# A change to a kernel

A Trainium2 kernel in raw Bass. Each change is traced through the code before it is run; then its result is given, and at the end why.

## The inputs

From the reference program:

~~~python
D_MODEL = 1024
BATCH = 1
SEQ = 512
DEPTH = 1
N_META = 16
CHUNK = 128
PAD = CHUNK - N_META
RET_HEADS = 4
RET_DK = D_MODEL // RET_HEADS
RET_DV = 2 * RET_DK
SB_HEADS = D_MODEL // 64
SB_DH = 64
D_FF = -(-8 * D_MODEL // (3 * 256)) * 256
ROPE_BASE = 10000.0
NORM_EPS = 1e-6
GN_EPS = 1e-5
PROJ_SPLIT = (
    RET_HEADS * RET_DK,
    RET_HEADS * RET_DK,
    RET_HEADS * RET_DV,
    RET_HEADS * RET_DV,
    SB_HEADS * SB_DH,
    SB_HEADS * SB_DH,
    SB_HEADS * SB_DH,
    D_MODEL,
    D_MODEL,
)
PROJ_WIDTH = sum(PROJ_SPLIT)
HEAD_DIM = 64
MIX_WIDTH = D_MODEL
W_A = MIX_WIDTH // 2
W_B = MIX_WIDTH - W_A
N_HEADS_A = W_A // HEAD_DIM
N_HEADS_B = W_B // HEAD_DIM
CONV_A_WIDTH = 3
CONV_B_WIDTH = 31
IN_PROJ_WIDTH = 3 * W_A + 2 * W_B
D_FF_2 = ((8 * D_MODEL // 3 + 255) // 256) * 256
RMS_EPS = 1e-6
LN_EPS = 1e-5
_drawn_inputs = setup_inputs
def setup_inputs(seed=0):
    out = dict(first_inputs(seed))
    for name, value in second_inputs(seed + 1).items():
        if name != "x":
            out[name + "_2"] = value
    return out
def setup_inputs(seed=0):
    import zlib
    import numpy as np
    out = dict(_drawn_inputs(seed))
    spreads = {}
    factors = {'norm_mix_post': 2.669,
     'norm_ffn_pre': 2.716,
     'norm_ffn_post': 12.965,
     'conv_b_bias_2': 43.416,
     'ln_b_gain_2': 155.24,
     'ln_b_bias_2': 200.0,
     'pre_mix_norm_2': 4.566,
     'post_mix_norm_2': 15.38,
     'pre_ffn_norm_2': 3.675,
     'post_ffn_norm_2': 17.784,
     'meta_tokens_2': 2.678}
    for name, (base, spread) in spreads.items():
        noise = np.random.default_rng([zlib.crc32(name.encode()), seed]).standard_normal(out[name].shape)
        drawn = base * np.exp(spread * noise) if base else spread * noise
        out[name] = __import__('jax').numpy.asarray(drawn.astype(out[name].dtype))
    for name, factor in factors.items():
        out[name] = (out[name] * factor).astype(out[name].dtype)
    return out
~~~

## The kernel

This version passes the check below. Parts that the changes do not touch are left out, as marked.

~~~python
from contextlib import ExitStack
import numpy as np
import concourse.bass as bass
from concourse import mybir
F32 = mybir.dt.float32
F32R = mybir.dt.float32r
ACT = mybir.ActivationFunctionType
ALU = mybir.AluOpType
P = 128
D = 1024
DT = D // P
SEQ = 512
META = 16
FULL = META + SEQ
HALF = FULL // 2
X_PITCH = 576
MROWS = 4 * META
UNIT = 2048
RET_HEADS, RET_DK, RET_DV = 4, 256, 512
QUADS = 4
SB_DH = 64
D_FF = 2816
FF_PAIRS = D_FF // 256
WA = WB = 512
CT = WA // P
# ... lines 26 to 29 left out
KEY_LEN = [SEQ - P * b for b in range(BLOCKS)]
PACKED = sum(KEY_LEN)
KEY_BANK = [0, 1, 2, 2]
KEY_COL = [0, 0, 0, 256]
# ... lines 34 to 37 left out
def plan():
# ... lines 39 to 63 left out
    for name, kinds in phases:
        start[name] = (u, s)
        u += len(kinds)
        s += sum(STRIPS[k] for k in kinds)
    return start, u, s
# ... lines 69 to 74 stand in the diff
    def __init__(self, phase, i=0, per_u=0, per_s=0, depth=2, first=0):
        assert per_u % 2 == 0 and per_s % depth == 0
        self.depth = depth
        self.first = first
        self.phase = phase
        self.u0, self.s0 = START[phase]
        self.i, self.per_u, self.per_s = i, per_u, per_s
    def unit(self, j):
        return self.u0 + j - self.per_u * self.first + self.per_u * self.i
    def ring(self, j):
        return (self.u0 + j) % 2
    def loads(self, j):
        return (self.u0 + j) // 2 + 1 - (self.per_u // 2) * self.first + (self.per_u // 2) * self.i
    def strip(self, j):
        return self.s0 + j - self.per_s * self.first + self.per_s * self.i
    def four(self):
        assert self.s0 % 4 == 0
        return Place(self.phase, self.i, self.per_u, self.per_s, 4, self.first)
    def eight(self):
        return Place(self.phase, self.i, self.per_u, self.per_s, 8, self.first)
    def bank(self, j):
        if self.depth == 8:
            return (j + 4) % 8
        return (self.s0 + j) % self.depth * max(1, 4 // self.depth)
class Steps:
    def __init__(self, sem, names):
        self.sem, self.names, self.n = sem, list(names), 0
        self.index = {x: k for k, x in enumerate(self.names)}
        assert len(self.index) == len(self.names)
    def at(self, name, i=0):
        return self.index[name] + 1 + len(self.names) * i
# ... lines 106 to 110 left out
def build(nc, units, xfm, meta2, consts, dec, vecs, out):
# ... lines 112 to 114 left out
    def sem(name):
        return ctx.enter_context(nc.semaphore(name))
    X_buf = sb("X_hi", [P, DT, X_PITCH], F32R, align=256)
    X_hi = X_buf[:, :, X_PITCH - FULL:]
    XM = X_buf[:, :, 0:MROWS]
    X_lo = sb("X_lo", [P, DT, X_PITCH], F32R, align=256)[:, :, X_PITCH - FULL:]
    acc = sb("acc", [P, DT, SEQ])
    w_raw = [sb(f"w_raw{n}", [P, UNIT]) for n in range(2)]
    w_hi = [sb(f"w_hi{n}", [P, UNIT], F32R) for n in range(2)]
    w_lo = [sb(f"w_lo{n}", [P, UNIT], F32R) for n in range(2)]
    ones = sb("ones", [P, P])
    vec = sb("vec", [P, VEC_COLS])
    psum = ctx.enter_context(nc.psum_tensor("psum", [P, 8, 512], F32))
# ... lines 128 to 190 left out
    std = sb("std", [P, FULL])
    sq = sb("sq", [P, 2, FULL])
    normed = sb("normed", [P, 2, FULL])
    sq_sum = normed[:, 0, 0:SEQ]
    meta2_f = sb("meta2_f", [P, DT, META])
    ffns = ExitStack()
    M_hi = sb("M_hi", [P, 2, 2, SEQ], F32R, ffns, 2048)
    M_lo = sb("M_lo", [P, 2, 2, SEQ], F32R, ffns, 2048)
# ... lines 199 to 202 left out
    first_hi = [M_hi[:, :, :, :].rearrange("p a b c -> p (a b c)"), sb("first_hi", [P, UNIT], F32R, ffns)[:, :]]
    first_lo = [M_lo[:, :, :, :].rearrange("p a b c -> p (a b c)"), sb("first_lo", [P, UNIT], F32R, ffns)[:, :]]
# ... lines 205 to 223 left out
    strip_done = sem("strip_done")
    strip_free = sem("strip_free")
# ... lines 226 to 228 left out
    x_loaded = sem("x_loaded")
# ... lines 230 to 232 left out
    stored = sem("stored")
    sq_done = sem("sq_done")
    sq_added = sem("sq_added")
    std_ready = sem("std_ready")
    norm_scaled = sem("norm_scaled")
# ... lines 238 to 243 stand in the diff
    mk_dve = Steps(sem("mk_dve"), ["m_sp", "m_lo", "am_lo"])
    mk_pe = Steps(sem("mk_pe"), ["m_scores", "m_rows", "y_meta"])
    y_out = sem("y_out")
    y_hi_ready = sem("y_hi_ready")
# ... lines 248 to 274 left out
    f_dve = Steps(sem("f_dve"), ["act0", "act1", "prod", "M_lo"])
# ... lines 276 to 288 left out
    y2_ready = sem("y2_ready")
    conv_step = sem("conv_step")
    def place_of(u, ring):
        for phase in ("ffn0", "ffn0_2"):
# ... lines 293 to 298 left out
    def ring3(u_hi_or_lo, kind):
        k, c = {"P": (8, 256), "R": (4, 512), "D": (2, 1024)}[kind]
        return u_hi_or_lo[:, :].rearrange("p (k c) -> p k c", k=k, c=c)
# ... lines 302 to 311 left out
    def as_f32(ap):
        return ap.bitcast(F32)
    def scaled(n):
        return DT * (n - (n > 2) - (n > 6))
    def g_col(name, k):
        o = VEC[name] + k
        return vec[:, o:o + 1]
# ... lines 319 to 327 left out
    def _(sync):
# ... lines 329 to 351 left out
        def loads(first, last, less=0):
# ... lines 353 to 368 left out
        loads(START["head_last"][0] + 2, START["ffn0"][0] - 2)
        sync.wait_ge(m_split_lo, DT)
        sync.dma_start(h[:, :, :].rearrange("p a b -> p (a b)"), xfm).then_inc(x_loaded, 16)
        sync.dma_start(meta2_f[:, :, :].rearrange("p a b -> p (a b)"), meta2).then_inc(x_loaded, 16)
# ... lines 373 to 383 stand in the diff
        pool.wait_ge(x_lo_ready, DT)
        for r in range(2):
            other = slice(SB_DH * (1 - r), SB_DH * (2 - r))
            for n, x in enumerate((K_hi, K_lo)):
                if r or n:
                    pool.wait_ge(keys_padded, 2 * r + n)
                nc.gpsimd.memset(as_f32(x[other, :, r, :]), 0.0).then_inc(keys_padded, 1)
        for n, x in enumerate((VM_hi[MROWS:P, :, :], VM_lo[MROWS:P, :, :], m_hi[MROWS:P, :], m_lo[MROWS:P, :])):
            pool.wait_ge(keys_padded, 4 + n)
            nc.gpsimd.memset(as_f32(x), 0.0).then_inc(keys_padded, 1)
        pool.wait_ge(keys_padded, 8)
        pool.wait_ge(cmat_ready, 1)
        nc.gpsimd.memset(acc[:, :, :], 0.0).then_inc(memset_done, 1)
        pool.wait_ge(strip_free, START["head0"][1])
        nc.gpsimd.memset(ret[:, :, :], 0.0).then_inc(ret_zero, 1)
        for x in (RVM_hi, RVM_lo, SM_hi, SM_lo):
            nc.gpsimd.memset(as_f32(x[:, :]), 0.0).then_inc(ret_zero, 1)
# ... lines 401 to 409 left out
    def _(pe):
        def mm3(dst, w2, x2, first, last, sig=None):
            nc.tensor.matmul(dst, w2[0], x2[0], start=first, stop=False, skip_group_check=True)
            nc.tensor.matmul(dst, w2[0], x2[1], start=False, stop=False, skip_group_check=True)
            m = nc.tensor.matmul(dst, w2[1], x2[0], start=False, stop=last, skip_group_check=True)
            if sig:
                m.then_inc(*sig)
        def weights_ready(at, j):
            u = at.unit(j)
            if added(u):
                pe.wait_ge(w_hi_ready, u + 1)
                pe.wait_ge(*lo_added(u))
            else:
                pe.wait_ge(w_lo_ready, u + 1 - (N_ADDED if at.u0 + j >= ADDED[1] else 0))
        def take(at, s, after_wide=None):
            if after_wide is not None and after_wide < 3:
                pe.wait_ge(strip_free, at.strip(s) - (1, 2, 2)[after_wide])
            elif not (type(at.strip(s)) is int and at.strip(s) < at.depth):
                pe.wait_ge(strip_free, at.strip(s) + 1 - at.depth)
        def unit(at, j, s, kind, width, x, cs=None, ready=None, after_wide=False, together=2):
            weights_ready(at, j)
            w = [ring3(r[at.ring(j)], kind) for r in (w_hi, w_lo)]
            tiles = {"P": 8, "R": 4, "D": 2}[kind]
# ... lines 433 to 446 left out
        def counted(sem, before):
            return lambda k: (sem, before + k + 1)
        def from_x(k, a, b):
            return X_hi[:, k, a:b], X_lo[:, k, a:b]
        def seq_of(hi, lo):
            return lambda k, a, b: (hi[:, k, a - META:b - META], lo[:, k, a - META:b - META])
        def sums(n, width, ks=range(DT)):
            if n and ks[0] == 0:
                pe.wait_ge(std_ready, 2 * n - 1)
            halves = [(0, HALF), (HALF, FULL)] if width == FULL else [(0, SEQ)]
            for k in ks:
                pe.wait_ge(sq_done, DT * n + k + 1)
                for hf, (a, b) in enumerate(halves):
                    m = nc.tensor.matmul(psum[:, 6 + hf, 0:b - a], ones[:, :], sq[:, k % 2, a:b],
                                         start=k == 0, stop=k == DT - 1, skip_group_check=True)
                m.then_inc(sq_added, 1)
        def post_sums(n, first):
            own = (DT - 2, DT - 1) if n % 2 else (DT - 1,)
            pe.wait_ge(std_ready, 2 * n - 1)
            pe.wait_ge(sq_added, DT * n + own[0] - 1)
            nc.tensor.matmul(psum[:, 6, :], ones[:, :], first, start=True, stop=False,
                             skip_group_check=True).then_inc(sq_added, 1)
            for k in own:
# ... lines 470 to 475 stand in the diff
                for hf, (a, b) in enumerate(((0, HALF), (HALF, FULL))):
                    m = nc.tensor.matmul(psum[:, 6 + hf, 0:HALF], ones[:, :], src[:, a:b], start=k < DT - 1,
                                         stop=k == DT - 1, skip_group_check=True)
                m.then_inc(sq_added, 1)
        def keep_warm(n, bank=5):
            for _ in range(n):
                nc.tensor.matmul(psum[:, bank, 0:P], ones[:, :], ones[:, :], start=True, stop=True)
# ... lines 483 to 486 left out
        def split(hi, lo, *ix):
            return hi[ix], lo[ix]
        ALL = slice(None)
        def value_strip(at, j, s, half, meta):
# ... lines 491 to 501 left out
            if half == 0:
                rows = meta.stop - meta.start
                for k in range(DT):
                    for y in w:
                        m = nc.tensor.matmul(psum[0:rows, at.bank(s) + 1, 0:256], XM[:, k, meta], y[:, k, :],
                                             start=k == 0 and y is w[0], stop=k == DT - 1 and y is w[1],
                                             skip_group_check=True)
                m.then_inc(strip_done, 1)
        def key_strip(at, j, s, ready=None, first=False):
# ... lines 511 to 513 left out
            for k in range(DT):
                if ready:
                    pe.wait_ge(*ready(k))
                last = k == DT - 1
# ... lines 518 to 632 left out
        at = Place("quad_start")
# ... lines 634 to 702 left out
        at = Place("head0")
        unit(at, 0, 0, "P", SEQ, from_x)
        unit(at, 1, 2, "P", FULL, from_x)
        gates("gate_b")
        ret_scores(0)
        loop(pe, RET_HEADS - 1, lambda i: head_body(Place("heads", i, 8, 20), i, True))
        head_body(Place("head_last"), RET_HEADS - 1, False)
# ... lines 710 to 733 stand in the diff
                unit(at, j + 1, s + 2, "P", SEQ, from_x)
            def down(at, j, s, i, slot):
                pe.wait_ge(f_dve.sem, f_dve.at("M_lo", i))
                unit(at, j, s, "D", SEQ, lambda k, a, b: (M_hi[:, slot, k, :], M_lo[:, slot, k, :]))
            def two(at, i0):
                for m in range(2):
# ... lines 740 to 751 stand in the diff
        keep_warm(16)
        sums(4, FULL)
        keep_warm(14)
        at = Place("conv_b")
        for j in range(4):
            unit(at, j, 2 * j, "P", FULL, from_x, None, counted(x_lo_ready, 2 * DT) if j == 0 else None)
        at = Place("conv_a")
        for j in range(6):
            unit(at, j, 2 * j, "P", FULL if j % 3 < 2 else SEQ, from_x)
        y2 = seq_of(y2_hi, y2_lo)
        at = Place("w_out2_a").eight()
        def sum_of(name, bank, ready, x):
            for pair in range(2):
                pe.wait_ge(c_dve.sem, c_dve.at(f"{ready}{pair}"))
                nc.tensor.matmul(psum[:, bank, :], ones[:, :], x(pair), start=pair == 0, stop=pair == 1,
                                 skip_group_check=True).then_inc(*c_pe.step(f"{name}{pair}"))
# ... lines 768 to 770 left out
        unit(at, 0, 0, "R", SEQ, y2, [2, 3])
        sum_of("var", VAR_BANK, "zq", lambda pair: z_squares(2 * pair))
        unit(at, 1, 4, "R", SEQ, y2, [0, 1])
        pe.wait_ge(c_dve.sem, c_dve.at("zc3"))
        unit(at, 1, 4, "R", SEQ, y2, [2])
# ... lines 776 to 790 stand in the diff
            return nc.scalar.activation(out_, in_, f, **kw)
        def split_hi(at, j):
            act.wait_ge(w_loaded[at.ring(j)], 16 * (at.loads(j) + 1))
            u = at.unit(j)
            if type(u) is int and added(u + 2):
                a(w_lo[at.ring(j)][:, :], w_raw[at.ring(j)][:, :], ACT.Copy, scale=-1.0).then_inc(w_neg_ready, 1)
            a(place_of(at.unit(j) + 2, at.ring(j))[0], w_raw[at.ring(j)][:, :], ACT.Copy).then_inc(w_hi_ready, 1)
        def strips(at, s, n=1):
            act.wait_ge(strip_done, at.strip(s) + n)
        def norm(n, src, width, k_split=None, first=None):
# ... lines 801 to 814 left out
            if width == FULL:
                dst, ps = wide(std[:, :]), psum[:, 6:8, 0:HALF]
            else:
                dst, ps = std[:, 0:SEQ], psum[:, 6, :]
            if n:
                act.wait_ge(norm_scaled, scaled(n))
            eps = "no_eps" if n % 4 == 3 else "norm_eps"
# ... lines 822 to 831 left out
        def squares(n, tile, width, ready, then=None):
            def src(k):
                ready(k)
                dst = sq[:, k % 2, 0:width]
                if k == 0 and n != 4:
                    dst = normed[:, 0, :] if n == 0 else sq_sum if n % 2 else h_sq[:, :]
                a(dst, tile(k), ACT.Square).then_inc(sq_done, 1)
                if then:
                    then(k)
            return src
        def use(functions):
            act.preload_act_table_set({"ln, exp": "natural_log_exp_and_others",
                                       "sigmoid": "sigmoid_and_others"}[functions])
# ... lines 845 to 939 left out
        at = Place("quad_start")
# ... lines 941 to 957 left out
        at = Place("quad_end")
# ... lines 959 to 981 left out
        def head_body(at, i, has_next):
# ... lines 983 to 1010 left out
            squares = [S_f[:, 0:SEQ], S_f[:, SEQ:2 * SEQ], sig[:, 0, 0:SEQ], sig[:, 1, 0:SEQ]]
# ... lines 1012 to 1027 left out
            act.wait_ge(r_act.sem, r_act.at("ln", i))
# ... lines 1029 to 1044 left out
        at = Place("head0")
# ... lines 1046 to 1051 left out
        loop(act, RET_HEADS - 1, lambda i: head_body(Place("heads", i, 8, 20), i, True))
        head_body(Place("head_last"), RET_HEADS - 1, False)
        at = Place("head_out")
        for k in range(DT):
            act.wait_ge(mixed, k + 1)
# ... lines 1057 to 1079 stand in the diff
                    act.wait_ge(strip_free, at.strip(s + c) + 1)
                    a(silu_a[:, c, :], gate_in[:, c, :], ACT.Sigmoid).then_inc(*f_act.step(f"sig{c}"))
                if split:
                    split_hi(at, j)
                    strips(at, s + 3)
                    split_hi(at, j + 1)
                act.wait_ge(f_dve.sem, f_dve.at("prod", i))
            def hidden(i, slot):
                a(M_hi[:, slot, :, :], silu_a[:, :, :], ACT.Copy).then_inc(*f_act.step("M_hi"))
# ... lines 1089 to 1095 left out
            base = FF_PAIRS * n
            use("sigmoid")
            gate_up(Place("ffn0" + tag, depth=6), 0, 0, base, False)
            hidden(base, 0)
            rounds = 5 if n == 0 else 4
            loop(act, rounds, lambda i: two(Place("ffn" + tag, i, 6, 24, 6), base + 2 * i, False))
# ... lines 1102 to 1110 stand in the diff
        use("sigmoid")
        act.wait_ge(strip_free, START["conv_b"][1])
        at = Place("conv_b")
        def take(at, s, n, f, dst, free=None):
            for c in range(2):
                strips(at, s + c)
                if free:
                    act.wait_ge(*free)
                if n == FULL:
                    a(wide(dst[:, c, :]), strip_view(at.bank(s + c), FULL), f).then_inc(strip_free, 1)
                else:
                    a(dst[:, c, :], strip_view(at.bank(s + c), SEQ), f).then_inc(strip_free, 1)
# ... lines 1123 to 1129 left out
        at = Place("conv_a")
        for half in range(2):
# ... lines 1132 to 1139 left out
        at = Place("w_out2_a").eight()
# ... lines 1141 to 1153 left out
        act.wait_ge(c_act.sem, c_act.at("ln"))
        a(std[:, 0:SEQ], std[:, 0:SEQ], ACT.Exp, scale=-0.5).then_inc(*c_act.step("std"))
        use("sigmoid")
        def z_hi(t):
            act.wait_ge(c_dve.sem, c_dve.at(f"yb{t}"))
            a(y2_hi[:, CT + t, :], z[:, t, :], ACT.Copy).then_inc(*c_act.step(f"zhi{t}"))
# ... lines 1160 to 1167 left out
                z_hi(t - 1)
        z_hi(CT - 1)
        first_half(range(4, DT))
        split_hi(at, 1)
# ... lines 1172 to 1185 stand in the diff
        v = nc.vector
        def split_lo(at, j):
            dve.wait_ge(w_hi_ready, at.unit(j) + 3)
            hi, lo = place_of(at.unit(j) + 2, at.ring(j))
            v.tensor_tensor(lo, w_raw[at.ring(j)][:, :], as_f32(hi), ALU.subtract).then_inc(w_lo_ready, 1)
        def strips(at, s, n=1):
            dve.wait_ge(strip_done, at.strip(s) + n)
        def stt(out_, in0, scalar, in1, op0, op1):
            return v.scalar_tensor_tensor(out=out_, in0=in0, scalar=scalar, in1=in1, op0=op0, op1=op1)
        def norm_split(n, s, width, gain):
            dve.wait_ge(std_ready, 2 * n + 2)
            cols = slice(0, FULL) if width == FULL else slice(META, FULL)
            def lo(k):
                dve.wait_ge(x_hi_ready, DT * s + k + 1)
                v.tensor_tensor(X_lo[:, k, cols], normed[:, k % 2, 0:width], as_f32(X_hi[:, k, cols]),
                                ALU.subtract).then_inc(x_lo_ready, 1)
# ... lines 1202 to 1209 left out
        def norm_add(n, p, gain, then=None):
            dve.wait_ge(std_ready, 2 * n + 2)
            for k in range(DT):
                stt(normed[:, k % 2, 0:SEQ], acc[:, k, :], g_col(gain, k), std[:, 0:SEQ],
                    ALU.mult, ALU.mult).then_inc(norm_scaled, 1)
                dve.wait_ge(norm_scaled, scaled(n) + k + 1)
                v.tensor_tensor(h[:, k, META:FULL], h[:, k, META:FULL], normed[:, k % 2, 0:SEQ], ALU.add)\
                    .then_inc(post_done, 1)
                if then:
                    then(k)
        def first_split(u):
            dve.wait_ge(w_loaded[u], 16)
            v.tensor_copy(w_hi[u][:, :], w_raw[u][:, :]).then_inc(w_hi_ready, 1)
            dve.wait_ge(w_hi_ready, u + 1)
            v.tensor_tensor(w_lo[u][:, :], w_raw[u][:, :], as_f32(w_hi[u][:, :]), ALU.subtract)\
                .then_inc(w_lo_ready, 1)
        def add_squares(n, k):
            dve.wait_ge(sq_done, DT * n + k + 1)
            if k > 1:
# ... lines 1229 to 1243 stand in the diff
        first_split(0)
        dve.wait_ge(vec_in, 16)
        for n in range(4):
            dve.wait_ge(x_in[n], 16)
# ... lines 1248 to 1250 left out
        def softplus(g, first=None, then=None):
            if first:
                first()
            for n in (1, 2, 0):
                bank, off, w = PARTS[n]
                if n != 2:
                    dve.wait_ge(hd_act.sem, hd_act.at(f"ln{n}", g))
# ... lines 1258 to 1334 left out
        def add_up(dst, at, s, ms, norm=None):
            for n, m in enumerate(ms):
                strips(at, s + n)
                v.tensor_tensor(dst[:, m, :], dst[:, m, :], strip_view(at.bank(s + n), SEQ), ALU.add)\
                    .then_inc(strip_free, 1)
                if norm and m == 1 and norm % 4 == 3:
                    dve.wait_ge(sq_done, DT * norm + 1)
                    dve.wait_ge(eps_ready, norm // 4 + 1)
                    v.tensor_tensor(sq_sum, sq_sum, eps_v[:, :], ALU.add).then_inc(eps_added, 1)
                    dve.wait_ge(eps_added, norm // 4 + 1)
                if norm and 1 < m < DT - 1:
                    add_squares(norm, m - 1)
# ... lines 1347 to 1393 left out
        at = Place("quad_start")
# ... lines 1395 to 1405 left out
        at = Place("quad_end")
# ... lines 1407 to 1516 left out
            dve.wait_ge(r_act.sem, r_act.at("std", i))
# ... lines 1518 to 1546 left out
        at = Place("head0")
# ... lines 1548 to 1562 left out
        at = Place("head_out").four()
# ... lines 1564 to 1567 left out
        for m in range(DT):
# ... lines 1569 to 1574 left out
            dve.wait_ge(strip_free, at.strip(m) + 1)
            v.tensor_tensor(acc[:, m, :], acc[:, m, :], ret[:, m, :], ALU.add).then_inc(mixed, 1)
            if m % 4 == 3:
                split_lo(at, m // 4)
# ... lines 1579 to 1596 stand in the diff
                    strips(at, s + c)
                    v.tensor_tensor(gate_in[:, c, :], strip_view(at.bank(s + c), SEQ), std[:, 0:SEQ], ALU.mult)\
                        .then_inc(strip_free, 1)
                if split:
                    split_lo(at, j)
                for c in range(2):
                    dve.wait_ge(f_act.sem, f_act.at(f"sig{c}", i))
                    v.tensor_tensor(silu_a[:, c, :], silu_a[:, c, :], gate_in[:, c, :], ALU.mult)\
                        .then_inc(*f_dve.step(f"act{c}"))
                for c in range(2):
                    strips(at, s + 2 + c)
                    dve.wait_ge(f_dve.sem, f_dve.at(f"act{c}", i))
                    v.tensor_tensor(silu_a[:, c, :], silu_a[:, c, :], strip_view(at.bank(s + 2 + c), SEQ), ALU.mult)\
                        .then_inc(strip_free, 1)
                dve.wait_ge(strip_free, at.strip(s + 3) + 1)
                v.tensor_copy(silu_a[:, 0, 0:1], silu_a[:, 0, 0:1]).then_inc(*f_dve.step("prod"))
            def hidden_lo(i, slot):
                dve.wait_ge(f_act.sem, f_act.at("M_hi", i))
# ... lines 1615 to 1625 left out
            base = FF_PAIRS * n
            at = Place("ffn0" + tag, depth=6)
            dve.wait_ge(std_ready, 2 * (4 * n + 2) + 2)
            gate_up(at, 0, 0, base, False)
            hidden_lo(base, 0)
            dve.wait_ge(acc_zero, n + 1)
            rounds = 5 if n == 0 else 4
            loop(dve, rounds, lambda i: two(Place("ffn" + tag, i, 6, 24, 6), base + 2 * i, False))
# ... lines 1634 to 1640 stand in the diff
        norm_add(3, 1, "post_ffn")
        split_lo(Place("ffn_end"), 0)
        norm_split(4, 2, FULL, "pre_mix2")
        LEFT = TAPS_B - 1
# ... lines 1645 to 1647 left out
        def taps(n):
            for _ in range(n):
# ... lines 1650 to 1653 left out
                if k == 0:
                    ins = v.tensor_scalar(z[:, t, :], shifted, w, g_col("conv_b_bias", t), ALU.mult, ALU.add)
                else:
                    dve.wait_ge(conv_step, TAP_ORDER.index((t, k - 1)) + 1)
                    ins = stt(z[:, t, :], shifted, w, z[:, t, :], ALU.mult, ALU.add)
# ... lines 1659 to 1669 left out
        def short_conv(half):
# ... lines 1671 to 1675 left out
            for k in range(TAPS_A):
                for c in range(2):
# ... lines 1678 to 1681 left out
                    if k == 0:
                        ins = v.tensor_scalar(c_in[:, c, 0:SEQ], shifted, w, None, ALU.mult)
                    else:
                        ins = stt(c_in[:, c, 0:SEQ], shifted, w, c_in[:, c, 0:SEQ], ALU.mult, ALU.add)
# ... lines 1686 to 1730 left out
        dve.wait_ge(c_act.sem, c_act.at("std"))
        for t in range(CT):
            v.tensor_tensor(z[:, t, :], z[:, t, :], std[:, 0:SEQ], ALU.mult).then_inc(*c_dve.step(f"zn{t}"))
        def z_lo(t):
            dve.wait_ge(c_act.sem, c_act.at(f"zhi{t}"))
            v.tensor_tensor(y2_lo[:, CT + t, :], z[:, t, :], as_f32(y2_hi[:, CT + t, :]), ALU.subtract)\
                .then_inc(y2_ready, 1)
# ... lines 1738 to 1742 left out
                z_lo(t - 1)
        z_lo(CT - 1)
        split_lo(Place("w_out2_a"), 1)
        at = Place("w_out2_b").eight()
        split_lo(at, 0)
# ... lines 1748 to 1759 stand in the diff
    return [(t, tiles[:q].count(t)) for q, t in enumerate(tiles)]
TAP_ORDER = tap_order()
assert sorted(TAP_ORDER) == [(t, k) for t in range(CT) for k in range(TAPS_B)]
MEAN_BANK, VAR_BANK = 2, 3
# ... lines 1764 to 1775 left out
def constants():
# ... lines 1777 to 1779 left out
    half = RET_DK // 2
# ... lines 1781 to 1795 left out
    scale = RET_DK ** -0.5
# ... lines 1797 to 1803 left out
def lay_out(inp):
# ... lines 1805 to 1810 left out
    w_in, w_ret, w_sb, w_out = (inp[n][0] for n in ("w_in", "w_ret_out", "w_sb_out", "w_out"))
    w_fi, w_fo, w_in2, w_out2 = (inp[n][0] for n in ("w_ffn_in", "w_ffn_out", "w_in_2", "w_out_2"))
    w_g, w_u, w_d = (inp[n][0] for n in ("w_gate_2", "w_up_2", "w_down_2"))
    rq, rk, rv, rg, sq, sk, sv, ga, gb = np.cumsum([0, 1024, 1024, 2048, 2048, 1024, 1024, 1024, 1024])
# ... lines 1815 to 1881 left out
~~~

## The check

Each version is built for the chip and then run in the instruction-level simulator with its race detector on. The run must end, and the outputs must be finite and agree with the reference within bounds. A version can fail by a data race, a semaphore race, a deadlock, NaN or inf, wrong values, a read of memory that it has not written, or a refusal by the build. The simulator fills memory that was never written with NaN and refuses most reads of bytes that still belong to an earlier tile.

## Change 1, to the kernel above

~~~diff
--- before.py
+++ after.py
@@ -69,6 +69,26 @@
 START, N_UNITS, N_STRIPS = plan()
 ADDED = (START["conv_b"][0] + 2, START["w_out2_b"][0] + 1)
 N_ADDED = ADDED[1] - ADDED[0]
+TOKENS = (slice(0, HALF - META), slice(HALF - META, SEQ))
+COLUMNS = ((META, HALF), (HALF, FULL))
+HALVED = {1: 6, 5: 4, 7: 2}
+HALF_BANKS = {1: ((2, 3), (7, 2)), 5: ((0, 1, 2, 3), (4, 5, 7, 2)), 7: ((4, 5, 0, 1, 2, 3), (7, 4, 5, 0, 1, 2))}
+SUM_BANKS = {1: (6, 3), 5: (6, 3), 7: (6, 3)}
+class Early:
+    def __init__(self, n):
+        self.n, self.first = n, HALVED[n]
+        earlier = [f for m, f in HALVED.items() if m < n]
+        self.order = len(earlier)
+        self.tiles = sum(DT - f for f in earlier)
+        self.adds = sum(DT - 2 - f for f in earlier)
+    def tile(self, k):
+        return self.tiles + k - self.first + 1
+    def add(self, k):
+        return self.adds + k - self.first + 1
+    def bank(self, k, part):
+        return HALF_BANKS[self.n][part][k - self.first]
+    def sums(self, part):
+        return SUM_BANKS[self.n][part]
 def added(u):
     return type(u) is int and ADDED[0] <= u < ADDED[1]
 class Place:
@@ -238,6 +258,16 @@
     x_hi_ready = sem("x_hi_ready")
     x_lo_ready = sem("x_lo_ready")
     post_done = sem("post_done")
+    half_done = sem("half_done")
+    acc_half = sem("acc_half")
+    sq_half = sem("sq_half")
+    sq_half_added = sem("sq_half_added")
+    sum_half = sem("sum_half")
+    std_half = sem("std_half")
+    scaled_half = sem("scaled_half")
+    post_half = sem("post_half")
+    x_hi_half = sem("x_hi_half")
+    x_lo_half = sem("x_lo_half")
     km_ready = sem("km_ready")
     qk_act = Steps(sem("qk_act"), ["K_hi0", "K_hi1", "Q_hi"])
     mk_act = Steps(sem("mk_act"), ["m_abs", "m_exp", "m_ln", "m_hi", "am_exp", "am_hi"])
@@ -373,11 +403,17 @@
         loads(START["ffn0"][0] - 2, ADDED[0] + 2)
         for u in range(ADDED[0] + 2, N_UNITS):
             load(u, u % 2, N_ADDED)
+        def store(k, n, part):
+            a, b = COLUMNS[part]
+            sync.dma_start(out.rearrange("p (a b) -> p a b", a=DT)[:, k:k + n, TOKENS[part]], h[:, k:k + n, a:b])\
+                .then_inc(stored, 16)
+        for n in range(2):
+            sync.wait_ge(post_half, DT * Early(7).order + 4 * n + 4)
+            store(4 * n, 4, 0)
         for n in range(4):
             sync.wait_ge(post_done, 3 * DT + 2 * n + 2)
-            sync.dma_start(out.rearrange("p (a b) -> p a b", a=DT)[:, 2 * n:2 * n + 2, :],
-                           h[:, 2 * n:2 * n + 2, META:FULL]).then_inc(stored, 16)
-        sync.wait_ge(stored, 16 * 4)
+            store(2 * n, 2, 1)
+        sync.wait_ge(stored, 16 * 6)
     @block.gpsimd
     def _(pool):
         nc.gpsimd.memset(ones[:, :], 1.0).then_inc(ones_ready, 1)
@@ -470,6 +506,34 @@
                 pe.wait_ge(sq_done, DT * n + k + 1)
                 nc.tensor.matmul(psum[:, 6, :], ones[:, :], sq[:, k % 2, 0:SEQ], start=False, stop=k == DT - 1,
                                  skip_group_check=True).then_inc(sq_added, 1)
+        def half(n, at, j, s, kind, x, c, part):
+            a, b = COLUMNS[part]
+            w = [ring3(r[at.ring(j)], kind) for r in (w_hi, w_lo)]
+            tiles = {"P": 8, "R": 4, "D": 2}[kind]
+            for k in range(tiles):
+                last = k == tiles - 1
+                mm3(psum[:, Early(n).bank(s + c, part), 0:b - a], [y[:, k, c * P:(c + 1) * P] for y in w], x(k, a, b),
+                    k == 0, last, (strip_done if part else half_done, 1) if last else None)
+        def half_sums(n, part):
+            e, cols = Early(n), TOKENS[part]
+            dst = psum[:, e.sums(part), 0:cols.stop - cols.start]
+            if part == 0:
+                pe.wait_ge(std_ready, 2 * n - 1)
+                pe.wait_ge(sq_added, DT * n + e.first - 1)
+                pe.wait_ge(sq_half_added, e.add(DT - 3))
+            else:
+                pe.wait_ge(acc_half, e.tile(DT - 1))
+                pe.wait_ge(sq_added, DT * n + DT - 3)
+            m = nc.tensor.matmul(dst, ones[:, :], sq_sum[:, cols], start=True, stop=False, skip_group_check=True)
+            for k in (DT - 2, DT - 1):
+                if part:
+                    m.then_inc(sq_added, 1)
+                    pe.wait_ge(sq_done, DT * n + k + 1)
+                else:
+                    pe.wait_ge(sq_half, e.tile(k))
+                m = nc.tensor.matmul(dst, ones[:, :], sq[:, k % 2, cols], start=False, stop=k == DT - 1,
+                                     skip_group_check=True)
+            m.then_inc(sq_added if part else sum_half, 1)
         def first_sums():
             for k, src in ((DT - 3, normed[:, 0, :]), (DT - 1, sq[:, (DT - 1) % 2, :])):
                 pe.wait_ge(*((sq_done, DT) if k == DT - 1 else (sq_added, DT - 2)))
@@ -710,24 +774,38 @@
         out_units(Place("head_out").four(), 0, 0, RET_HEADS - 1)
         def out_product(phase, x, n, ready=None):
             at = Place(phase).four()
-            for j in range(4):
+            for j in range(3):
                 unit(at, j, 2 * j, "P", SEQ, x, None, ready if j == 0 else None)
-            post_sums(n, sq_sum)
+            weights_ready(at, 3)
+            for c in range(2):
+                pe.wait_ge(strip_free, at.strip(2 + c) + 1)
+                half(n, at, 3, 6, "P", x, c, 0)
+            half(n, at, 3, 6, "P", x, 0, 1)
+            half_sums(n, 0)
+            pe.wait_ge(acc_half, Early(n).tile(6))
+            half(n, at, 3, 6, "P", x, 1, 1)
         out_product("w_out", from_x, 1, counted(m_split_lo, 0))
-        keep_warm(20)
         def ffn(tag, n):
-            def up_first(at, ready):
+            def up_first(at):
                 for j in range(2):
                     weights_ready(at, j)
                 for s in range(4):
                     take(at, s)
-                for k in range(DT):
-                    pe.wait_ge(*ready(k))
-                    for j in range(2):
-                        w = [ring3(r, "P") for r in (first_hi[j], first_lo[j])]
-                        for c in range(2):
-                            mm3(psum[:, at.bank(2 * j + c), :], [y[:, k, c * P:(c + 1) * P] for y in w],
-                                from_x(k, META, FULL), k == 0, k == DT - 1, (strip_done, 1) if k == DT - 1 else None)
+                for part, (a, b) in enumerate(COLUMNS):
+                    for k in range(DT):
+                        if part:
+                            pe.wait_ge(x_lo_ready, (2 * n + 1) * DT + k + 1)
+                        else:
+                            pe.wait_ge(x_lo_half, n * DT + k + 1)
+                        last = k == DT - 1
+                        for j in range(2):
+                            w = [ring3(r, "P") for r in (first_hi[j], first_lo[j])]
+                            for c in range(2):
+                                mm3(psum[:, at.bank(2 * j + c), TOKENS[part]], [y[:, k, c * P:(c + 1) * P] for y in w],
+                                    from_x(k, a, b), k == 0 and part == 0, last,
+                                    (strip_done, 1) if last and part else None)
+                        if part == 0 and k == 2:
+                            half_sums(4 * n + 1, 1)
                 post_sums(4 * n + 2, h_sq[:, :])
             def up(at, j, s):
                 unit(at, j, s, "P", SEQ, from_x)
@@ -740,12 +818,28 @@
                     up(at, 3 * m, 12 * m)
                     down(at, 3 * m + 2, 12 * m + 4, i0 + m, m)
             base = FF_PAIRS * n
-            up_first(Place("ffn0" + tag, depth=6), counted(x_lo_ready, (2 * n + 1) * DT))
+            up_first(Place("ffn0" + tag, depth=6))
             rounds = 5 if n == 0 else 4
             loop(pe, rounds, lambda i: two(Place("ffn" + tag, i, 6, 24, 6), base + 2 * i))
             if n:
                 two(Place("ffn_last" + tag, depth=6), base + 2 * rounds)
-            down(Place("ffn_end" + tag, depth=6), 0, 0, base + FF_PAIRS - 1, 0)
+            if n == 0:
+                down(Place("ffn_end" + tag, depth=6), 0, 0, base + FF_PAIRS - 1, 0)
+                return
+            at = Place("ffn_end" + tag, depth=6)
+            pe.wait_ge(f_dve.sem, f_dve.at("M_lo", base + FF_PAIRS - 1))
+            m = seq_of(M_hi[:, 0, :, :], M_lo[:, 0, :, :])
+            unit(at, 0, 0, "D", SEQ, m, [0, 1])
+            for c in range(2, DT):
+                take(at, c)
+                half(7, at, 0, 0, "D", m, c, 0)
+            for c in range(2, DT):
+                if c > 2:
+                    pe.wait_ge(acc_half, Early(7).tile(c - 1))
+                half(7, at, 0, 0, "D", m, c, 1)
+                if c == 3:
+                    half_sums(7, 0)
+            half_sums(7, 1)
         ffn("", 0)
         keep_warm(12, 7)
         post_sums(3, sq_sum)
@@ -776,15 +870,18 @@
         pe.wait_ge(c_act.sem, c_act.at("ln"))
         unit(at, 1, 4, "R", SEQ, y2, [3])
         at = Place("w_out2_b").eight()
-        for j in range(2):
-            unit(at, j, 4 * j, "R", SEQ, lambda k, a, b: y2(CT + k, a, b), None,
-                 counted(y2_ready, CT) if j == 0 else None, False, 4)
-        pe.wait_ge(strip_free, at.strip(3) + 1)
-        keep_warm(8, 7)
-        post_sums(5, sq_sum)
-        keep_warm(20)
+        y_b = lambda k, a, b: y2(CT + k, a, b)
+        unit(at, 0, 0, "R", SEQ, y_b, None, counted(y2_ready, CT), False, 4)
+        weights_ready(at, 1)
+        for c in range(4):
+            half(5, at, 1, 4, "R", y_b, c, 0)
+        for c in range(4):
+            pe.wait_ge(*((acc_half, Early(5).tile(6)) if c == 3 else (strip_free, at.strip((0, 1, 3)[c]) + 1)))
+            half(5, at, 1, 4, "R", y_b, c, 1)
+            if c == 0:
+                pe.wait_ge(strip_free, at.strip(2) + 1)
+                half_sums(5, 0)
         ffn("_2", 1)
-        post_sums(7, sq_sum)
     @block.scalar
     def _(act):
         def a(out_, in_, f, **kw):
@@ -1057,23 +1154,63 @@
             a(X_hi[:, k, META:FULL], acc[:, k, :], ACT.Copy).then_inc(m_split_hi, 1)
             if k % 4 == 3:
                 split_hi(at, k // 4)
-        def product_norm(phase, n):
-            at = Place(phase)
-            def next_weights(k):
-                for j in {1: (0,), 3: (1,), 5: (2, 3)}.get(k, ()):
-                    split_hi(at, j)
-                if k == DT - 2:
-                    split_hi(Place("ffn0"), 0)
-            norm(n, squares(n, lambda k: acc[:, k, :], SEQ,
-                            lambda k: act.wait_ge(strip_free, at.strip(k) + 1), next_weights), SEQ)
-        product_norm("w_out", 1)
-        def pre_ffn(n, s, gain, at):
-            def split_first(k):
-                act.wait_ge(post_done, DT * (n // 2 - 1) + k + 1)
-                a(X_hi[:, k, META:FULL], h[:, k, META:FULL], ACT.Copy, scale=g_col(gain, k)).then_inc(x_hi_ready, 1)
+        def full_square(n, k, at):
+            act.wait_ge(strip_free, at.strip(k) + 1)
+            if k >= 3:
+                act.wait_ge(sq_added, DT * n + k - 2)
+            a(sq[:, k % 2, 0:SEQ] if k else sq_sum, acc[:, k, :], ACT.Square).then_inc(sq_done, 1)
+        def half_square(n, k, part, at):
+            e, cols = Early(n), TOKENS[part]
+            if part:
+                act.wait_ge(strip_free, at.strip(k) + 1)
+            else:
+                act.wait_ge(acc_half, e.tile(k))
+            if part == 0 and k - 2 >= e.first:
+                act.wait_ge(sq_half_added, e.add(k - 2))
+            elif k > 2:
+                act.wait_ge(sq_added, DT * n + k - 2)
+            a(sq[:, k % 2, cols], acc[:, k, cols], ACT.Square).then_inc(sq_done if part else sq_half, 1)
+        def half_std(n, part):
+            e, cols = Early(n), TOKENS[part]
+            if part:
+                act.wait_ge(sq_added, DT * (n + 1))
+            else:
+                act.wait_ge(sum_half, e.order + 1)
+                act.wait_ge(norm_scaled, scaled(n))
+            ready, before = (std_ready, 2 * n) if part else (std_half, 2 * e.order)
+            eps = "no_eps" if n % 4 == 3 else "norm_eps"
+            a(std[:, cols], psum[:, e.sums(part), 0:cols.stop - cols.start], ACT.Ln, scale=1.0 / D, bias=g_col(eps, 0))\
+                .then_inc(ready, 1)
+            act.wait_ge(ready, before + 1)
+            a(std[:, cols], std[:, cols], ACT.Exp, scale=-0.5).then_inc(ready, 1)
+        def x_hi_of(n, k, part, gain):
+            c0, c1 = COLUMNS[part]
+            act.wait_ge(*((post_done, DT * (n // 2) + k + 1) if part else (post_half, DT * Early(n).order + k + 1)))
+            a(X_hi[:, k, c0:c1], h[:, k, c0:c1], ACT.Copy, scale=g_col(gain, k))\
+                .then_inc(x_hi_ready if part else x_hi_half, 1)
+        at = Place("w_out")
+        use("ln, exp")
+        for k in range(6):
+            full_square(1, k, at)
+            for j in {1: (0,), 3: (1,), 5: (2, 3)}.get(k, ()):
+                split_hi(at, j)
+        half_square(1, 6, 0, at)
+        split_hi(Place("ffn0"), 0)
+        half_square(1, 7, 0, at)
+        half_square(1, 6, 1, at)
+        half_std(1, 0)
+        x_hi_of(1, 0, 0, "pre_ffn")
+        half_square(1, 7, 1, at)
+        x_hi_of(1, 1, 0, "pre_ffn")
+        x_hi_of(1, 2, 0, "pre_ffn")
+        half_std(1, 1)
+        for k in range(3, DT):
+            x_hi_of(1, k, 0, "pre_ffn")
+        def pre_ffn(n, gain, at):
             norm(n, squares(n, lambda k: h[:, k, META:FULL], SEQ, lambda k: None,
-                            lambda k: split_hi(at, 1) if k == 2 else None), SEQ, None, split_first)
-        pre_ffn(2, 1, "pre_ffn", Place("ffn0"))
+                            lambda k: split_hi(at, 1) if k == 2 else None), SEQ, None,
+                 lambda k: x_hi_of(n - 1, k, 1, gain))
+        pre_ffn(2, "pre_ffn", Place("ffn0"))
         def ffn(tag, n):
             def gate_up(at, j, s, i, split=True):
                 for c in range(2):
@@ -1102,9 +1239,21 @@
             if n:
                 two(Place("ffn_last" + tag, depth=6), base + 2 * rounds, True)
             at = Place("ffn_end" + tag, depth=6)
-            m = 4 * n + 3
-            norm(m, squares(m, lambda k: acc[:, k, :], SEQ,
-                            lambda k: act.wait_ge(strip_free, at.strip(k) + 1)), SEQ)
+            if n == 0:
+                norm(3, squares(3, lambda k: acc[:, k, :], SEQ,
+                                lambda k: act.wait_ge(strip_free, at.strip(k) + 1)), SEQ)
+                return
+            use("ln, exp")
+            for k in range(2):
+                full_square(7, k, at)
+            for k in range(2, DT):
+                half_square(7, k, 0, at)
+            for k in range(2, 4):
+                half_square(7, k, 1, at)
+            half_std(7, 0)
+            for k in range(4, DT):
+                half_square(7, k, 1, at)
+            half_std(7, 1)
         ffn("", 0)
         split_hi(Place("ffn_end"), 0)
         norm(4, squares(4, lambda k: h[:, k, :], FULL, lambda k: act.wait_ge(post_done, DT + k + 1)), FULL, 2)
@@ -1172,14 +1321,28 @@
         at = Place("w_out2_b")
         act.wait_ge(y2_ready, DT)
         split_hi(at, 0)
-        def next_weights(k):
+        use("ln, exp")
+        for k in range(4):
+            full_square(5, k, at)
             if k == 2:
                 split_hi(at, 1)
-            if k == 6:
-                split_hi(Place("ffn0_2"), 0)
-        norm(5, squares(5, lambda k: acc[:, k, :], SEQ,
-                        lambda k: act.wait_ge(strip_free, at.strip(k) + 1), next_weights), SEQ)
-        pre_ffn(6, 3, "pre_ffn2", Place("ffn0_2"))
+        half_square(5, 4, 0, at)
+        half_square(5, 5, 0, at)
+        split_hi(Place("ffn0_2"), 0)
+        half_square(5, 6, 0, at)
+        half_square(5, 7, 0, at)
+        half_square(5, 4, 1, at)
+        half_std(5, 0)
+        half_square(5, 5, 1, at)
+        x_hi_of(5, 0, 0, "pre_ffn2")
+        half_square(5, 6, 1, at)
+        x_hi_of(5, 1, 0, "pre_ffn2")
+        half_square(5, 7, 1, at)
+        x_hi_of(5, 2, 0, "pre_ffn2")
+        half_std(5, 1)
+        for k in range(3, DT):
+            x_hi_of(5, k, 0, "pre_ffn2")
+        pre_ffn(6, "pre_ffn2", Place("ffn0_2"))
         ffn("_2", 1)
     @block.vector
     def _(dve):
@@ -1229,15 +1392,55 @@
                 dve.wait_ge(sq_added, DT * n + k - 1)
             dst = normed[:, 0, :] if n == 0 else sq_sum if n % 2 else h_sq[:, :]
             v.tensor_tensor(dst, dst, sq[:, k % 2, 0:SEQ if n else FULL], ALU.add).then_inc(sq_added, 1)
-        def add_and_split(n, s, post, pre, at):
-            def split(k):
-                dve.wait_ge(x_hi_ready, DT * s + k + 1)
-                stt(X_lo[:, k, META:FULL], h[:, k, META:FULL], g_col(pre, k), as_f32(X_hi[:, k, META:FULL]),
-                    ALU.mult, ALU.subtract).then_inc(x_lo_ready, 1)
-                if 1 < k:
-                    add_squares(n + 1, k - 1)
-            norm_add(n, s - 1, post, lambda k: split(k - 1) if k else None)
-            split(DT - 1)
+        def add_half_squares(n, k, part):
+            e, cols = Early(n), TOKENS[part]
+            if part:
+                dve.wait_ge(sq_done, DT * n + k + 1)
+            else:
+                dve.wait_ge(sq_half, e.tile(k))
+            if part == 0 and k > e.first:
+                dve.wait_ge(sq_half_added, e.add(k - 1))
+            else:
+                dve.wait_ge(sq_added, DT * n + k - 1)
+            v.tensor_tensor(sq_sum[:, cols], sq_sum[:, cols], sq[:, k % 2, cols], ALU.add)\
+                .then_inc(sq_added if part else sq_half_added, 1)
+        def half_strip(n, at, k, part, copy=False):
+            e, cols = Early(n), TOKENS[part]
+            if part:
+                strips(at, k)
+            else:
+                dve.wait_ge(half_done, e.tile(k))
+            dst, src = acc[:, k, cols], psum[:, e.bank(k, part), 0:cols.stop - cols.start]
+            ins = v.tensor_copy(dst, src) if copy else v.tensor_tensor(dst, dst, src, ALU.add)
+            ins.then_inc(strip_free if part else acc_half, 1)
+            if e.first < k < DT - 1:
+                add_half_squares(n, k - 1, part)
+            elif k == e.first and part == 0:
+                add_squares(n, k - 1)
+        def add_half(n, gain, k, part):
+            e, cols, (c0, c1) = Early(n), TOKENS[part], COLUMNS[part]
+            done, before = (norm_scaled, scaled(n)) if part else (scaled_half, DT * e.order)
+            if k == 0:
+                dve.wait_ge(*((std_ready, 2 * n + 2) if part else (std_half, 2 * e.order + 2)))
+            stt(normed[:, k % 2, cols], acc[:, k, cols], g_col(gain, k), std[:, cols], ALU.mult, ALU.mult)\
+                .then_inc(done, 1)
+            dve.wait_ge(done, before + k + 1)
+            v.tensor_tensor(h[:, k, c0:c1], h[:, k, c0:c1], normed[:, k % 2, cols], ALU.add)\
+                .then_inc(post_done if part else post_half, 1)
+        def split_half(n, gain, k, part):
+            c0, c1 = COLUMNS[part]
+            ffn_n = n // 4
+            dve.wait_ge(*((x_hi_ready, DT * (2 * ffn_n + 1) + k + 1) if part else (x_hi_half, DT * ffn_n + k + 1)))
+            stt(X_lo[:, k, c0:c1], h[:, k, c0:c1], g_col(gain, k), as_f32(X_hi[:, k, c0:c1]),
+                ALU.mult, ALU.subtract).then_inc(x_lo_ready if part else x_lo_half, 1)
+        def second_half(n, post, pre, at):
+            for k in range(DT + 1):
+                if k < DT:
+                    add_half(n, post, k, 1)
+                if k:
+                    split_half(n, pre, k - 1, 1)
+                    if k > 2:
+                        add_squares(n + 1, k - 2)
             split_lo(at, 1)
         for k in range(1, DT - 1):
             add_squares(0, k)
@@ -1579,18 +1782,26 @@
         mixed_lo(DT - 1)
         def out_product(phase, n):
             at = Place(phase).four()
-            for m in range(DT):
+            for m in range(6):
                 strips(at, m)
                 v.tensor_copy(acc[:, m, :], strip_view(at.bank(m), SEQ)).then_inc(strip_free, 1)
-                if 1 < m < DT - 1:
+                if 1 < m:
                     add_squares(n, m - 1)
                 for j in {1: (0,), 3: (1,), 5: (2, 3)}.get(m, ()):
                     split_lo(at, j)
-                if m == DT - 1:
-                    split_lo(Place("ffn0"), 0)
+            half_strip(n, at, 6, 0, True)
+            half_strip(n, at, 7, 0, True)
+            split_lo(Place("ffn0"), 0)
+            half_strip(n, at, 6, 1, True)
+            dve.wait_ge(x_loaded, 32)
+            add_half(n, "post_mix", 0, 0)
+            half_strip(n, at, 7, 1, True)
+            for k in range(DT):
+                split_half(n, "pre_ffn", k, 0)
+                if k < DT - 1:
+                    add_half(n, "post_mix", k + 1, 0)
         out_product("w_out", 1)
-        dve.wait_ge(x_loaded, 32)
-        add_and_split(1, 1, "post_mix", "pre_ffn", Place("ffn0"))
+        second_half(1, "post_mix", "pre_ffn", Place("ffn0"))
         def ffn(tag, n):
             def gate_up(at, j, s, i, split=True):
                 for c in range(2):
@@ -1634,7 +1845,17 @@
             if n:
                 two(Place("ffn_last" + tag, depth=6), base + 2 * rounds, True)
             at = Place("ffn_end" + tag, depth=6)
-            add_up(acc, at, 0, range(DT), 4 * n + 3)
+            if n == 0:
+                add_up(acc, at, 0, range(DT), 3)
+                return
+            add_up(acc, at, 0, range(2), 7)
+            for k in range(2, DT):
+                half_strip(7, at, k, 0)
+            for k in range(2, DT):
+                half_strip(7, at, k, 1)
+            for part in range(2):
+                for k in range(DT):
+                    add_half(7, "post_ffn2", k, part)
         ffn("", 0)
         v.tensor_copy(h[:, :, 0:META], meta2_f[:, :, :]).then_inc(memset_done, 1)
         dve.wait_ge(memset_done, 2)
@@ -1748,12 +1969,25 @@
         dve.wait_ge(strip_free, at.strip(0))
         add_up(acc, at, 0, range(3), 5)
         split_lo(at, 1)
-        add_up(acc, at, 3, range(3, 6), 5)
-        add_up(acc, at, 6, range(6, DT), 5)
+        add_up(acc, at, 3, range(3, 4), 5)
+        half_strip(5, at, 4, 0)
+        half_strip(5, at, 5, 0)
         split_lo(Place("ffn0_2"), 0)
-        add_and_split(5, 3, "post_mix2", "pre_ffn2", Place("ffn0_2"))
+        half_strip(5, at, 6, 0)
+        half_strip(5, at, 7, 0)
+        half_strip(5, at, 4, 1)
+        half_strip(5, at, 5, 1)
+        add_half(5, "post_mix2", 0, 0)
+        half_strip(5, at, 6, 1)
+        split_half(5, "pre_ffn2", 0, 0)
+        add_half(5, "post_mix2", 1, 0)
+        half_strip(5, at, 7, 1)
+        for k in range(1, DT):
+            split_half(5, "pre_ffn2", k, 0)
+            if k < DT - 1:
+                add_half(5, "post_mix2", k + 1, 0)
+        second_half(5, "post_mix2", "pre_ffn2", Place("ffn0_2"))
         ffn("_2", 1)
-        norm_add(7, 3, "post_ffn2")
     ctx.close()
 def tap_order():
     tiles = [0] * 13 + [1, 0] * 18 + [1, 2] * 7 + [1, 3] * 6 + [3, 2] * 24 + [3]
~~~

### Trace

1. Hunks in order.
 - Constants: `TOKENS` (0:256-8=248, 248:512), `COLUMNS` (16:264, 264:528), `HALVED`, `HALF_BANKS`, `SUM_BANKS`, class `Early`.
 - Ten new semaphores.
 - Sync: six stores replace four.
 - PE: `half`, `half_sums`; `out_product`, `up_first`, the `ffn` tail and `w_out2_b` rewritten; three `post_sums` and some `keep_warm` calls removed.
 - ACT: `full_square`, `half_square`, `half_std`, `x_hi_of`, and their call sequences.
 - DVE: `add_half_squares`, `half_strip`, `add_half`, `split_half`, `second_half`, and their call sequences.

2. Index bases. Early(1): first 6, order 0, tiles 0, adds 0. Early(5): `earlier=[6]`, order 1, tiles 2, adds 0 (8-2-6). Early(7): `earlier=[6,4]`, order 2, tiles 2+4=6, adds 0+2=2.
 `tile` for n=1 gives 1,2; n=5 gives 3..6; n=7 gives 7..12. `half_done`, `acc_half` and `sq_half` each rise 2, 4, 6 times, which matches. `add` for n=1: add(5)=0, so the wait in `half_sums(1,0)` is trivial. n=5: add(4)=1, add(5)=2=add(DT-3). n=7: add(2)=3 to add(5)=6.

3. How many `add_half_squares` run in part 0? `half_strip` calls it for `e.first < k < 7` with k-1: n=1 none (6<k<7); n=5 k=5,6 gives 4,5, two; n=7 k=3..6 gives 2..5, four. These agree with add(). At k == first, part 0, `add_squares(n,k-1)` runs: n=1 adds square 5, n=5 square 3, n=7 square 1. Part 1 gives n=5 squares 4,5 and n=7 squares 2..5.

4. `sq_added` totals. The old order is squares 1..6 on DVE (square 0 goes straight to `sq_sum`), then PE. `add_squares(n,k)` waits `DT*n+k-1` for k > 1, so before n the count is 8n, and add k brings 8n+k.
 n=1: adds 1..5 give 8+5. `half_sums(1,0)` waits `DT*n+first-1`=13, met. Part 1 waits `DT+5`=13, met. In part 1 the first matmul increments to 14, the k=6 matmul to 15 and the final one to 16; the loop increments m (previous) at each k, then the last, so three increments. `half_std` part 1 waits 16. This agrees.
 n=5: adds 1..3 to 43, part 1 adds 4,5 to 45, PE to 48. n=7: add 1 to 57, part 1 adds to 61, PE to 64. All agree.
 For n=2 and 6, `post_sums` with n even has `own=(7,)`: DVE adds 1..6, then PE adds 2. In `second_half`, k=3..8 gives `add_squares(n+1,1..6)`. Agrees.

5. sq slot reuse. `half_square(1,6,0)` writes sq[:,0,0:248]: k-2=4 < first, so the wait is `sq_added` 8+4=12, square 4 consumed. `half_square(1,7,0)` waits 13. `half_square(1,6,1)` writes sq[:,0,248:512] after `sq_added` 12. Disjoint columns; square 4 was full width and consumed. `half_square(1,7,1)`: 13. Closed.
 n=7 part 1, k=4: waits `sq_added` 56+2=58, that is part 1's square 2 added. k=2: the `elif k>2` skips, and sq[:,0] part 1 was last written by norm 6, read by its post_sums long before. k=3 part 1 waits 57: square 1 added. Part 0, k=2: no wait; the previous sq[:,0] user is norm 6, whose sums preceded std_ready. k=3 part 0: k-2=1<2, waits 57. Closed.

6. PSUM banks for n=1. `out_product`'s depth 4 `bank(j)=(s0+j)%4`. Strips 6,7 of the ring use banks b and b+1; HALF_BANKS part 0 gives 2,3, part 1 gives 7,2, which needs s0%4==0, asserted by `four`. Part 0 into bank 2 waits `strip(2)+1`, that is strip 2 freed, while bank 2's last use before strip 6 is strip 2. Strip 3 is bank 3. Closed.
 Part 1 c=0 goes to bank 7 with `SUM_BANKS` part 0 in bank 6: who last read 7? `head_out` is depth 4 on banks 0..3; the earlier users are in the heads, before. Part 1 c=1 goes to bank 2 after `acc_half` tile(6), so the part 0 reader is done. The part 1 sums go to bank 3 after `acc_half` tile(7), so bank 3 is read.

7. Does `up_first`, depth 6, hit bank 3 or 2? `max(1,4//6)`=1, so `bank=(s0+j)%6`, four banks from s0. `take` waits `strip_free >= strip(s)+1-6`, so for s=0 the sixth strip back: strips of w_out up to its 3rd (index 2) freed; for s=3, index 5 freed. w_out strips 6 and 7 may be unfreed then. Strip 6 part 1 is in bank 7, strip 7 part 1 in bank 2, sums in 3. So `up_first` must not use 2,3,7 or 6 before these close. The s0 value is not printed: `plan` is left out. A check through n=7: `ffn_end_2` has `take(at,c)` bank for c=2.. against HALF_BANKS 4,5,0,1,2,3 for c=2..7; hence c=0 is bank 2, so s0%6==2. ffn_2 has 4 + 4·24 + 24 = 124 strips before it, 124%6=4, so ffn0_2 s0%6=4: banks 4,5,0,1. For n=0: `out_product` reaches ffn0 with unknown s0; conv_b 8, conv_a 12, w_out2_a 8, w_out2_b 8 plus 132 in ffn_2 and 4+120+8=132 in ffn0. From ffn0 to ffn0_2: 132+36=168, 168%6=0. So ffn0 starts at bank 4 too: banks 4,5,0,1. These avoid 2,3,6,7.

8. Banks 4,5,0,1 against n=5. Depth 8 `bank(j)=(j+4)%8`: strips 0..7 on 4,5,6,7,0,1,2,3. Part 0 of k=4..7 uses 0,1,2,3, which were last used by w_out2_a strips (strips 4..7); w_out2_b strip 4..7 do not `take`. DVE executes `dve.wait_ge(strip_free, at.strip(0))`, showing w_out2_a fully freed on DVE, but does PE wait? `unit(at,0,0,...,together=4)` takes strips 0..3, strip(3)+1-8 frees only w_out2_a strips through 3. Strips 4..7 of w_out2_a occupy banks 0..3. The passing code's unit 1 would take strip 4+s, needing w_out2_a strip 4..7 freed. The new code has only `weights_ready(at,1)` followed by `half`, no `take`.

9. Is that closed by another wait? `weights_ready(at,1)` waits for unit 1's lo weights. That unit is at `w_out2_b` j=1, index ADDED[1]: `ADDED[1]=START["w_out2_b"][0]+1`, not added, so it waits `w_lo_ready` of u+1-N_ADDED. That increment is DVE's `split_lo(at,0)` or `split_lo(Place("w_out2_a"),1)`: split_lo(at,j) produces unit j+2, so unit 1 of w_out2_b (two units in w_out2_a, j 0,1) is w_out2_a j=3, that is w_out2_a's unit 1 plus 2 = w_out2_b unit 1. So it comes from `split_lo(Place("w_out2_a"),1)`, printed before `split_lo(at,0)` on DVE. The freeing of w_out2_a strips 4..7 is by ACT (`first_half(range(4, DT))`), printed in ACT before `split_hi(at, 1)`. `split_hi(w_out2_a,1)` follows `first_half(range(4,DT))` and produces w_hi_ready for that unit; `split_lo` waits `w_hi_ready` unit+3, so PE's wait is transitively after ACT issued the copies of strips 4..7. ACT is strict FIFO; the later ACT increment implies the earlier reads finished only if completions stay in order. The bank order is thus carried through `w_hi_ready` → `w_lo_ready` → PE, in one engine's in-order queue.

10. n=5 part 1 goes to banks 4,5,7,2: c=0 waits strip 0 (bank 4), c=1 strip 1 (bank 5), c=2 strip 3 (bank 7), c=3 `acc_half` tile(6) (bank 2). Sums in 6 wait strip 2. `half_sums(5,1)` into bank 3 waits tile(7). `up_first` ffn0_2 then takes banks 4,5,0,1: strip s=0 waits `strip(0)-5`, i.e. w_out2_b strips through index 2 freed; s=1 index 3; s=2 index 4; s=3 index 5. Bank 4 holds strip 4 part 1, whose free is index 4, and s=3's take comes before the matmuls, giving index 5 (banks 4,5 read). Banks 0,1 were part 0 of k=4,5, read earlier on DVE. Closed.

11. Deadlock: n=5 DVE `add_half(5,..,0,0)` waits std_half 4; ACT `half_std(5,0)` waits sum_half 2; PE `half_sums(5,0)` after c=0 needs sq_half of 7 and sq_half_added 2. ACT's `half_square(5,4,1)` before it waits strip_free of 4, DVE `half_strip(5,at,4,1)`, before `add_half`. No cycle. `up_first` part 0 k=2 then `half_sums(1)` needs only x_lo_half k 0..2; ACT gives x_hi 0..2 before `half_std(.,1)`. Closed. n=7: PE c waits acc_half tile(c-1), DVE does part 0 first. Closed; bank 7 then 4,5,0,1,2 are each freed by those waits.

12. std columns: ACT's Ln for n=1 waits `norm_scaled` scaled(1). Part 1 writes other columns. normed slot 0 holds `sq_sum`: `add_half(1,0,0)` writes normed[:,0,0:248] after std_half, so after the part 0 sums read it; part 1 columns still hold sq_sum until std_ready. Closed. `eps` for n=7: `no_eps`, with the eps add formerly in `add_up` at m==1, kept by `add_up(...,range(2),7)`. It lands before squares 1.. are added. Closed. `scaled_half` 8 per order; n=7 before 16. `add_half` on alternate slots waits only its own scaling; the following `stt` into slot k%2 comes behind the wait for the scaling of the tile between, which DVE issued after the reading add. The former `norm_add` had the same wait.

13. Stores: `post_half` 16+4 and 16+8, `post_done` 26 onward; 6·16=96. Closed.

14. Weighing: no certain fault found. The riskiest access is the w_out2_b half matmul into banks 0..3 without a `take`, closed through `w_lo_ready` behind ACT's queue order. Forecast: it runs through, with a residual risk of a race there.

Verdict before the run: it passes the check (chance of passing: 66 in 100).

### Result

The version passed the check.

## Why change 1 passed

A near version failed with a data race:

~~~text
PsumBankConflict: PSUM bank conflict (core 0): DVE READ(psum) and the earlier PE WRITE(psum) both use PSUM bank 2, partitions 0-31, and nothing orders them: the earlier instruction is PE instruction #5275 and engine DVE is only synchronized with PE instructions through #5232.
Prior Instruction I-4486 :  PE Matmult out=[dt.float32@psum_set+1272:[[4096, 128], [1, 264]]] in=[dt.float32r@X_hi_set+3768:[[4608, 128], [1, 264]], dt.float32r@w_hi1_set+1536:[[2048, 128], [1, 128]]] start_tensor_calc=False stop_tensor_calc=False tile_size=(128, 128) tile_position=(0, 0) 
[cut]
~~~

From that version to this one (the hunks that bear on the fault; 2 others are left out):

~~~diff
--- before.py
+++ after.py
@@ -73,7 +73,9 @@
 COLUMNS = ((META, HALF), (HALF, FULL))
 HALVED = {1: 6, 5: 4, 7: 2}
+HALF_BANKS = {1: ((2, 3), (7, 2)), 5: ((0, 1, 2, 3), (4, 5, 7, 2)), 7: ((4, 5, 0, 1, 2, 3), (7, 4, 5, 0, 1, 2))}
+SUM_BANKS = {1: (6, 3), 5: (6, 3), 7: (6, 3)}
 class Early:
     def __init__(self, n):
-        self.first = HALVED[n]
+        self.n, self.first = n, HALVED[n]
         earlier = [f for m, f in HALVED.items() if m < n]
         self.order = len(earlier)
@@ -84,4 +86,8 @@
     def add(self, k):
         return self.adds + k - self.first + 1
+    def bank(self, k, part):
+        return HALF_BANKS[self.n][part][k - self.first]
+    def sums(self, part):
+        return SUM_BANKS[self.n][part]
 def added(u):
     return type(u) is int and ADDED[0] <= u < ADDED[1]
@@ -501,16 +507,15 @@
                 nc.tensor.matmul(psum[:, 6, :], ones[:, :], sq[:, k % 2, 0:SEQ], start=False, stop=k == DT - 1,
                                  skip_group_check=True).then_inc(sq_added, 1)
-        def half(at, j, s, kind, x, c, part):
+        def half(n, at, j, s, kind, x, c, part):
             a, b = COLUMNS[part]
             w = [ring3(r[at.ring(j)], kind) for r in (w_hi, w_lo)]
             tiles = {"P": 8, "R": 4, "D": 2}[kind]
-            if part == 0:
-                take(at, s + c)
             for k in range(tiles):
                 last = k == tiles - 1
-                mm3(psum[:, at.bank(s + c), TOKENS[part]], [y[:, k, c * P:(c + 1) * P] for y in w], x(k, a, b),
-                    k == 0 and part == 0, last, (strip_done if part else half_done, 1) if last else None)
+                mm3(psum[:, Early(n).bank(s + c, part), 0:b - a], [y[:, k, c * P:(c + 1) * P] for y in w], x(k, a, b),
+                    k == 0, last, (strip_done if part else half_done, 1) if last else None)
         def half_sums(n, part):
             e, cols = Early(n), TOKENS[part]
+            dst = psum[:, e.sums(part), 0:cols.stop - cols.start]
             if part == 0:
                 pe.wait_ge(std_ready, 2 * n - 1)
@@ -518,7 +523,7 @@
                 pe.wait_ge(sq_half_added, e.add(DT - 3))
             else:
+                pe.wait_ge(acc_half, e.tile(DT - 1))
                 pe.wait_ge(sq_added, DT * n + DT - 3)
-            m = nc.tensor.matmul(psum[:, 6, cols], ones[:, :], sq_sum[:, cols], start=part == 0, stop=False,
-                                 skip_group_check=True)
+            m = nc.tensor.matmul(dst, ones[:, :], sq_sum[:, cols], start=True, stop=False, skip_group_check=True)
             for k in (DT - 2, DT - 1):
                 if part:
@@ -773,8 +778,11 @@
                 unit(at, j, 2 * j, "P", SEQ, x, None, ready if j == 0 else None)
             weights_ready(at, 3)
-            for c, part in ((0, 0), (1, 0), (0, 1), (1, 1)):
-                half(at, 3, 6, "P", x, c, part)
-                if (c, part) == (0, 1):
-                    half_sums(n, 0)
+            for c in range(2):
+                pe.wait_ge(strip_free, at.strip(2 + c) + 1)
+                half(n, at, 3, 6, "P", x, c, 0)
+            half(n, at, 3, 6, "P", x, 0, 1)
+            half_sums(n, 0)
+            pe.wait_ge(acc_half, Early(n).tile(6))
+            half(n, at, 3, 6, "P", x, 1, 1)
         out_product("w_out", from_x, 1, counted(m_split_lo, 0))
         def ffn(tag, n):
@@ -824,7 +832,10 @@
             unit(at, 0, 0, "D", SEQ, m, [0, 1])
             for c in range(2, DT):
-                half(at, 0, 0, "D", m, c, 0)
+                take(at, c)
+                half(7, at, 0, 0, "D", m, c, 0)
             for c in range(2, DT):
-                half(at, 0, 0, "D", m, c, 1)
+                if c > 2:
+                    pe.wait_ge(acc_half, Early(7).tile(c - 1))
+                half(7, at, 0, 0, "D", m, c, 1)
                 if c == 3:
                     half_sums(7, 0)
@@ -863,9 +874,12 @@
         unit(at, 0, 0, "R", SEQ, y_b, None, counted(y2_ready, CT), False, 4)
         weights_ready(at, 1)
-        for part in range(2):
-            for c in range(4):
-                half(at, 1, 4, "R", y_b, c, part)
-                if (c, part) == (0, 1):
-                    half_sums(5, 0)
+        for c in range(4):
+            half(5, at, 1, 4, "R", y_b, c, 0)
+        for c in range(4):
+            pe.wait_ge(*((acc_half, Early(5).tile(6)) if c == 3 else (strip_free, at.strip((0, 1, 3)[c]) + 1)))
+            half(5, at, 1, 4, "R", y_b, c, 1)
+            if c == 0:
+                pe.wait_ge(strip_free, at.strip(2) + 1)
+                half_sums(5, 0)
         ffn("_2", 1)
     @block.scalar
@@ -1396,5 +1411,5 @@
             else:
                 dve.wait_ge(half_done, e.tile(k))
-            dst, src = acc[:, k, cols], psum[:, at.bank(k), cols]
+            dst, src = acc[:, k, cols], psum[:, e.bank(k, part), 0:cols.stop - cols.start]
             ins = v.tensor_copy(dst, src) if copy else v.tensor_tensor(dst, dst, src, ALU.add)
             ins.then_inc(strip_free if part else acc_half, 1)
~~~

The place that could most easily break is the halved last strips of `w_out`. DVE drains the first token half while PE computes the second.

The near version put both halves in `at.bank(s + c)`. Its message names a PE write at `psum_set+1272`. As 1272 = 2·512 + 248, this is bank 2 from column 248. The inputs `X_hi_set+3768` (6·576 + 48 + 264) and `w_hi1_set+1536` (6·256) make it k=6, c=0, part 1. The DVE read is cut off; it is likely `half_strip(n, at, 6, 0, True)`, which waits only for `half_done` of part 0. The columns are disjoint, but the message conflicts by bank, and the Trainium skill's PSUM page says such accesses collide within a bank and quadrant on the chip.

Here `HALF_BANKS[1]` is `((2, 3), (7, 2))`: part 1 of tile 6 goes to bank 7. Tile 7 returns to bank 2 only after `pe.wait_ge(acc_half, Early(n).tile(6))`, which `half_strip` raises on draining bank 2. The part 1 sums use bank 3 after `acc_half` reaches `e.tile(DT - 1)`. The same pattern serves n=5 and n=7. The rule comes from the message and the skill page.

The trace in hindsight. The forecast was right. Step 6 decided it: it placed part 1 of the first tile in bank 7 and the second in bank 2 "after `acc_half` tile(6)", the ordering the near version lacked. Steps 10 and 11 carried this to n=5 and n=7.

Step 1's "256-8=248" is right: `HALF - META` is 264-16, and SEQ/2 - META/2 gives the same 248.

Step 4 is false in "squares 1..6 on DVE" for the odd norms: the old `post_sums` took squares 6 and 7 itself when n is odd, so DVE added 1 to 5, as the step's own counts then have it. Step 5 is false in "read by its post_sums": `sq[:,0]` last held square 6 of norm 6, which DVE adds, while `post_sums` reads `sq[:,1]` after waiting for that add. Step 11 is false for bank 7: the `acc_half` wait stands under `if c > 2`, so c=2 has none, and bank 7 is free by the earlier `strip_free` waits of `ffn_2`. None of these changes the verdict.

Step 6's claim on the last reader of bank 7 and step 9's on who frees strips 4 to 7 of `w_out2_a` rested on left-out lines (`first_half` is only called in print). Step 7's strip base was inferred from `HALF_BANKS`, with `plan` partly left out. The pass settles the doubt of step 8 for the simulator only.

To carry over. When a PSUM output is split by columns into halves so that one engine drains the first while TensorE writes the second, check that the halves lie in different banks, and that each return to a bank waits for the drain of what it held; disjoint columns of one bank are not enough.
